# A change to a kernel

A Trainium2 kernel in Tile for eight cores. Each change is traced through the code before it is run; then its result is given, and at the end why.

## The inputs

From the reference program:

~~~python
D_MODEL = 2048
BATCH = 1
SEQ = 1024
DEPTH = 1
DEC_BATCH = 1
DEC_SEQ = 512
PAST_LEN = 128
N_MEM = 256
DIL_PAIRS = ((128, 1), (512, 4), (2048, 16))
N_DIL = 3
A_HEADS = 4
A_HD = 128
A_WIDTH = A_HEADS * A_HD
B_HEADS = 8
Q_LORA = 512
KV_LORA = 512
D_NOPE = 128
D_ROPE = 64
D_V = 128
B_WIDTH = B_HEADS * D_V
ROPE_BASE = 10000.0
Q_BLOCK = 128
C_HEADS = 4
C_HD = 128
C_WIDTH = C_HEADS * C_HD
D_MIX = A_WIDTH + B_WIDTH + C_WIDTH
N_BUCKETS = 32
MAX_DISTANCE = 1024
EPS = 1e-6
NEG = -1e30
IN_SIZES = (N_DIL * A_WIDTH, A_WIDTH, A_WIDTH, A_WIDTH,
            Q_LORA, KV_LORA, D_ROPE, B_WIDTH,
            C_WIDTH, C_WIDTH)
D_IN = sum(IN_SIZES)
kernel_name = 'hybrid_dilated_mla_memory_encoder'
_drawn_inputs = setup_float32
def setup_float32(seed: int = 0) -> dict:
    key = jax.random.key(0)
    ks = jax.random.split(key, 16)
    def w(k, shape, fan_in):
        return jax.random.normal(k, shape, jnp.float32) * (fan_in ** -0.5)
    def gain(k, dim):
        return 1.0 + 0.01 * jax.random.normal(k, (DEPTH, dim), jnp.float32)
    return {
        'x_prompt': jax.random.normal(ks[0], (BATCH, SEQ, D_MODEL), jnp.float32),
        'x_sample': jax.random.normal(ks[1], (DEC_BATCH, DEC_SEQ, D_MODEL), jnp.float32),
        'mem_prompt': jax.random.normal(ks[2], (BATCH, N_MEM, D_MODEL), jnp.float32),
        'mem_sample': jax.random.normal(ks[3], (DEC_BATCH, N_MEM, D_MODEL), jnp.float32),
        'pre_gain': gain(ks[4], D_MODEL),
        'w_in': w(ks[5], (DEPTH, D_MODEL, D_IN), D_MODEL),
        'q_gain': gain(ks[6], Q_LORA),
        'w_uq': w(ks[7], (DEPTH, Q_LORA, B_HEADS * (D_NOPE + D_ROPE)), Q_LORA),
        'kv_gain': gain(ks[8], KV_LORA),
        'w_ukv': w(ks[9], (DEPTH, KV_LORA, B_HEADS * (D_NOPE + D_V)), KV_LORA),
        'mem_gain': gain(ks[10], D_MODEL),
        'w_mem_kv': w(ks[11], (DEPTH, D_MODEL, 2 * C_WIDTH), D_MODEL),
        'w_out': w(ks[12], (DEPTH, D_MIX, D_MODEL), D_MIX),
        'post_gain': gain(ks[13], D_MODEL),
        'rel_bias': 0.5 * jax.random.normal(ks[14], (N_BUCKETS, N_DIL * A_HEADS), jnp.float32),
    }
def setup_float32(seed=0):
    import zlib
    import numpy as np
    out = dict(_drawn_inputs(seed))
    spreads = {}
    factors = {'pre_gain': 4.446, 'q_gain': 8.0, 'kv_gain': 8.0, 'mem_gain': 8.0, 'post_gain': 7.833}
    for name, (base, spread) in spreads.items():
        noise = np.random.default_rng([zlib.crc32(name.encode()), seed]).standard_normal(out[name].shape)
        drawn = base * np.exp(spread * noise) if base else spread * noise
        out[name] = __import__('jax').numpy.asarray(drawn.astype(out[name].dtype))
    for name, factor in factors.items():
        out[name] = (out[name] * factor).astype(out[name].dtype)
    return out
def setup_inputs():
    return {k: jnp.asarray(v).astype(jnp.bfloat16) for k, v in setup_float32(0).items()}
~~~

## The kernel

This version passes the check below. Parts that the changes do not touch are left out, as marked.

~~~python
import numpy as np
import concourse.bass as bass
import concourse.tile as tile
from concourse import mybir
from concourse.kernels.custom_comms.mesh import (
    tile_mesh_allgather_device,
    tile_mesh_alltoall_device,
)
BF = mybir.dt.bfloat16
FH = mybir.dt.float16
F32 = mybir.dt.float32
ACTF = mybir.ActivationFunctionType
ALU = mybir.AluOpType
AX = mybir.AxisListType
GROUPS = [list(range(8))]
EPS = 1e-6
NEG = -1e30
ALL = ("core_a", "core_b", "hbm")
def input_shard_spec():
    return {
        "x_prompt": (None, ALL, None),
        "x_sample": (None, ALL, None),
    }
def _bucket(rel):
    n = abs(int(rel))
    b = 16 if rel > 0 else 0
    if n < 8:
        return b + n
    large = 8 + int(np.float32(np.log(np.float32(n) / np.float32(8)) / np.log(128.0) * 8))
    return b + min(large, 15)
def _onehot():
    oh = np.zeros((33, 9, 512), np.float32)
    for x in range(512):
        d = x - 256
        for i in range(7):
            rel = 4 * d + (i - 3)
            oh[_bucket(rel) if abs(rel) <= 64 else 32, i, x] = 1.0
        oh[_bucket(4 * d) if abs(d) <= 64 else 32, 7, x] = 1.0
        oh[_bucket(4 * d) if d % 4 == 0 else 32, 8, x] = 1.0
    return oh
# ... lines 41 to 57 left out
def kernel(tc, ins, outs):
# ... lines 59 to 61 left out
    w_mem, w_out = ins["w_mem_kv"], ins["w_out"]
    c_oh = nc.inline_tensor(_onehot().astype(ml_dtypes.bfloat16), name="c_oh")
    c_core = nc.inline_tensor(_percore(), name="c_core")
    c_id = nc.inline_tensor(
        np.concatenate([np.eye(128), np.eye(128)[::-1]], 1).astype(np.float16), name="c_id"
    )
    scr = nc.dram_tensor("bias_scr", [8, 10, 512], BF)
    pid = nc.partition_id()
    with (
        tc.tile_pool(name="const", bufs=1) as cst,
        tc.tile_pool(name="keep", bufs=1) as keep,
        tc.tile_pool(name="wch", bufs=4) as wpool,
        tc.tile_pool(name="tmp", bufs=3) as tmp,
        tc.psum_pool(name="ps", bufs=2) as ps,
    ):
        mid_cm = tc.tile_pool(name="mid", bufs=1)
        mid = mid_cm.__enter__()
        flip = [0]
        def evac(out, in_, scale=None):
            flip[0] ^= 1
            if flip[0]:
                nc.scalar.activation(out, in_, ACTF.Copy, scale=1.0 if scale is None else scale)
            elif scale is None:
                nc.vector.tensor_copy(out, in_)
            else:
                nc.vector.tensor_scalar_mul(out, in_, scale)
        def load_x(xp, xs):
            for r in range(4):
                nc.sync.dma_start(
                    xp[r * 32 : (r + 1) * 32, :],
                    ins["x_prompt"][0].rearrange("(m r) d -> r m d", r=4)[r],
                )
                nc.scalar.dma_start(
                    xs[r * 16 : (r + 1) * 16, :],
                    ins["x_sample"][0].rearrange("(m r) d -> r m d", r=4)[r],
                )
        x2 = wpool.tile([128, 4, 2048], BF, name="x2", tag="w")
        xp, xs = x2[:, 0], x2[0:64, 1]
        load_x(xp, xs)
        idj = cst.tile([128, 256], FH, name="idj")
        nc.gpsimd.dma_start(idj[:], c_id[:, :])
        ident, jflip = idj[:, 0:128], idj[:, 128:256]
        gains = cst.tile([128, 40], BF, name="gains")
        with nc.allow_non_contiguous_dma(reason="gain columns"):
            nc.gpsimd.dma_start(gains[:, 0:16], ins["pre_gain"][0].rearrange("(k p) -> p k", p=128))
            nc.gpsimd.dma_start(gains[:, 16:32], ins["mem_gain"][0].rearrange("(k p) -> p k", p=128))
            nc.gpsimd.dma_start(gains[:, 32:36], ins["q_gain"][0].rearrange("(k p) -> p k", p=128))
            nc.gpsimd.dma_start(gains[:, 36:40], ins["kv_gain"][0].rearrange("(k p) -> p k", p=128))
        gf = cst.tile([128, 40], F32, name="gf")
        nc.vector.tensor_copy(gf[:], gains[:])
        percore = cst.tile([128, 385], F32, name="percore")
        nc.gpsimd.dma_start(percore[:], c_core[bass.ds(pid, 1), :, :].squeeze(0))
        cos, sin, hmask = percore[:, 0:192], percore[:, 192:384], percore[:, 384:385]
        ones = cst.tile([128, 128], BF, name="ones")
        nc.vector.memset(ones[:], 1.0)
        mhalf = cst.tile([128, 8], F32, name="mhalf")
        nc.vector.memset(mhalf[:], -0.5)
        def rstd_rows(ss, n, dim, name):
            w = ss.shape[1]
            t = tmp.tile([128, w], F32, name=name + "a")
            nc.vector.tensor_scalar(t[:n], ss[:n], 1.0 / dim, EPS, op0=ALU.mult, op1=ALU.add)
            o = tmp.tile([128, w], F32, name=name + "b")
            nc.gpsimd.tensor_tensor(o[:n], t[:n], mhalf[:n, 0:w], op=ALU.pow)
            return o
        hT = keep.tile([128, 16, 192], FH, name="hT")
        with tc.tile_pool(name="early", bufs=1) as early:
            for src, n, c0 in ((xp, 128, 0), (xs, 64, 128)):
                junk = early.tile([128, 2048], BF, name="junk")
                ss = tmp.tile([128, 1], F32, name="ss")
                nc.scalar.activation(junk[:n], src[:n], ACTF.Square, accum_out=ss[:n])
                rs = rstd_rows(ss, n, 2048, "rs")
                xn = early.tile([128, 2048], FH, name="xn")
                nc.vector.tensor_scalar_mul(xn[:n], src[:n], rs[:n])
                per = 1024 // n
                for k0 in range(0, 16, per):
                    pt = ps.tile([128, 1024], FH, name="pt", tag="T")
# ... lines 138 to 149 left out
            def load_chunk(src3, nk, ncols, name):
                t = wpool.tile([128, nk, ncols], BF, name=name, tag="w", padded_shape=[128, 16, 512] if nk == 16 else None)
                h = nk // 2
                nc.sync.dma_start(t[:, 0:h], src3[:, 0:h])
                nc.sync.dma_start(t[:, h:nk], src3[:, h:nk])
                return t
            win3 = w_in[0].rearrange("(k p) c -> p k c", p=128)
            def proj2(lhs, rhs, nk):
                pj = ps.tile([128, 512], F32, name="pj", tag="J")
                v = pj[:, 0:384].rearrange("p (t n) -> p t n", t=2)
                for t, f in enumerate(lhs):
                    for k in range(nk):
                        nc.tensor.matmul(v[:, t], lhsT=f(k), rhs=rhs[:, k], start=(k == 0), stop=(k == nk - 1))
                return v
            def latent(off, gcol, name):
                w = load_chunk(win3[:, :, off : off + 512], 16, 512, "w" + name)
                raw = early.tile([128, 4, 192], F32, name="raw")
                sq = early.tile([128, 4, 192], BF, name="sq")
                for j in (0, 2):
                    v = proj2([lambda k, t=t: w[:, k, t * 128 : (t + 1) * 128] for t in (j, j + 1)], hT, 16)
                    nc.scalar.activation(sq[:, j : j + 2], v, ACTF.Square)
                    nc.vector.tensor_copy(raw[:, j : j + 2], v)
                pj = ps.tile([128, 512], F32, name="pjs", tag="J")
                for i, (c0, n) in enumerate(((0, 128), (128, 64))):
                    for j in range(4):
                        nc.tensor.matmul(pj[:n, i : i + 1], lhsT=sq[:, j, c0 : c0 + n], rhs=ones[:, 0:1],
                                         start=(j == 0), stop=(j == 3))
                rb = ps.tile([128, 512], F32, name="rb", tag="J")
                for i, (c0, n) in enumerate(((0, 128), (128, 64))):
                    col = tmp.tile([128, 1], F32, name="col")
                    nc.vector.tensor_copy(col[:n], pj[:n, i : i + 1])
                    r = rstd_rows(col, n, 512, "lr")
                    dg = early.tile([128, 128], FH, name="dg")
                    nc.vector.tensor_scalar_mul(dg[:n, :n], ident[:n, :n], r[:n])
                    nc.tensor.matmul(rb[:, c0 : c0 + n], lhsT=ones_h[:n, :], rhs=dg[:n, :n], start=True, stop=True)
                nt = early.tile([128, 4, 192], FH, name="nt" + name)
                for j in range(4):
                    nc.vector.scalar_tensor_tensor(
                        nt[:, j], raw[:, j], gf[:, gcol + j : gcol + j + 1], rb[:, 0:192], op0=ALU.mult, op1=ALU.mult
                    )
                return nt
            ones_h = cst.tile([128, 128], FH, name="ones_h")
            nc.vector.memset(ones_h[:], 1.0)
            sendB = mid.tile([128, 8, 960], FH, name="sendB")
            recvB = mid.tile([128, 8, 960], FH, name="recvB")
            SB = 192 ** -0.5
            ckvn = latent(3584, 36, "ckv")
            cqn = latent(3072, 32, "cq")
            wsm = wpool.tile([128, 4, 2048], BF, name="wsm", tag="w")
            wk = wsm[:, 0].rearrange("p (k t c) -> p k t c", k=16, t=2)
            wks = wsm[:, 1].rearrange("p (k t c) -> p k t c", k=16, t=2)
            wro = wsm[:, 2].rearrange("p (k h c) -> p k h c", k=4, h=8)
            wsw = wsm[:, 3].rearrange("p (k h c) -> p k h c", k=4, h=8)
# ... lines 203 to 206 left out
            def rope(v, scale, dsts, engine_last):
                t1 = early.tile([128, 192], F32, name="t1")
                t2 = early.tile([128, 192], F32, name="t2")
                nc.vector.scalar_tensor_tensor(t1[:], v[:, 0], scale, cos, op0=ALU.mult, op1=ALU.mult)
                nc.vector.scalar_tensor_tensor(t2[:], v[:, 1], scale, sin, op0=ALU.mult, op1=ALU.mult)
                for d in dsts:
                    nc.gpsimd.tensor_tensor(d, t1[:], t2[:], op=ALU.add)
            v = proj2([lambda k: wk[:, k].rearrange("p a b -> p (a b)"),
                       lambda k: wks[:, k].rearrange("p a b -> p (a b)")], hT, 16)
            krt = early.tile([128, 192], FH, name="krt")
# ... lines 217 to 220 left out
            for h in range(8):
                v = proj2([lambda k, o=o: wukv[:, k, h * 256 + o : h * 256 + o + 128] for o in (0, 128)], ckvn, 4)
                evac(sendB[:, h, 192:576].rearrange("p (t n) -> p t n", t=2), v)
            wuq4 = wuq[:].rearrange("p k (h c) -> p k h c", h=8)
            nc.gpsimd.tensor_copy(wsw[:, :, :, 0:32], wuq4[:, :, :, 160:192])
            nc.gpsimd.tensor_copy(wsw[:, :, :, 32:64], wuq4[:, :, :, 128:160])
            for h in range(0, 8, 2):
# ... lines 228 to 235 left out
            mT = wpool.tile([128, 16, 512], FH, name="mT", tag="w")
            for i in range(4):
                mr = early.tile([128, 2048], BF, name="mr")
                srcm = ins["mem_prompt"] if i < 2 else ins["mem_sample"]
                nc.sync.dma_start(mr[:], srcm[0, (i % 2) * 128 : (i % 2) * 128 + 128, :])
                junk = early.tile([128, 2048], BF, name="junk")
                ss = tmp.tile([128, 1], F32, name="ss")
                nc.scalar.activation(junk[:], mr[:], ACTF.Square, accum_out=ss[:])
                rs = rstd_rows(ss, 128, 2048, "rs")
                xn = early.tile([128, 2048], FH, name="xn")
                nc.vector.tensor_scalar_mul(xn[:], mr[:], rs[:])
                for k0 in (0, 8):
                    pt = ps.tile([128, 1024], FH, name="pt", tag="T")
# ... lines 249 to 257 left out
            wm = early.tile([128, 16, 128], BF, name="wm", bufs=1)
            nc.sync.dma_start(wm[:], w_mem[0].rearrange("(k p) c -> p k c", p=128)[:, :, bass.ds(pid * 128, 128)])
            pm = ps.tile([128, 512], F32, name="pm", tag="J")
            for k in range(16):
                nc.tensor.matmul(pm[:], lhsT=wm[:, k], rhs=mT[:, k], start=(k == 0), stop=(k == 15))
            mkv1 = early.tile([128, 512], FH, name="mkv1")
            nc.scalar.activation(mkv1[:], pm[:], ACTF.Copy)
            mkv = mid.tile([128, 8, 512], FH, name="mkv")
            tile_mesh_allgather_device(tc, mkv[:], mkv1[:], "R p f -> S p R f", replica_groups=GROUPS)
            rbt = cst.tile([33, 12], BF, name="rbt")
            nc.vector.memset(rbt[:], NEG)
            nc.gpsimd.dma_start(rbt[0:32, :], ins["rel_bias"][:, :])
            rb8 = cst.tile([33, 3, 2, 4], BF, name="rb8")
# ... lines 271 to 274 left out
            for i in range(9):
                oh = early.tile([33, 512], BF, name="oh", bufs=2)
                nc.gpsimd.dma_start(oh[:], c_oh[:, i, :])
                pb = ps.tile([128, 512], F32, name="pb", tag="J")
                g = 0 if i < 7 else i - 6
                nc.tensor.matmul(pb[:8], lhsT=rb8[:, g].rearrange("p t h -> p (t h)"), rhs=oh[:], start=True, stop=True)
                td = early.tile([8, 512], BF, name="td", bufs=2)
# ... lines 282 to 285 left out
            bg0 = mid.tile([128, 8, 160], BF, name="bg0")
            bg12 = mid.tile([128, 2, 384], BF, name="bg12")
            def toep(dst, slot, x0, w):
                base = scr3[bass.ds(pid, 1), slot, x0 - 127 + 256 : x0 - 127 + 256 + w]
                ap = bass.AP(base.tensor, base.offset, [[1, 128], [1, w]])
                nc.gpsimd.dma_start(dst, ap)
# ... lines 292 to 296 left out
            SA = 128 ** -0.5
            sendA = mid.tile([128, 8, 672], FH, name="sendA")
            recvA = mid.tile([128, 8, 672], FH, name="recvA")
# ... lines 300 to 307 left out
            for g in range(3):
                w = load_chunk(win3[:, :, g * 512 : g * 512 + 512], 16, 512, "wq")
                for j in (0, 2):
                    v = proj2([lambda k, t=t: w[:, k, t * 128 : (t + 1) * 128] for t in (j, j + 1)], hT, 16)
                    for t in (0, 1):
                        h = j + t
                        for c0, n, o in ((0, 32, 0), (128, 16, 64)):
# ... lines 315 to 319 left out
                            )
            tile_mesh_alltoall_device(tc, recvA[:], sendA[:], "R p S f -> S p R f", replica_groups=GROUPS)
        if True:
            att_cm = tc.tile_pool(name="att", bufs=2)
            att = att_cm.__enter__()
            cq = keep.tile([128, 4, 192], FH, name="cq")
            w = load_chunk(win3[:, :, 5184:5696], 16, 512, "wc")
            for j in (0, 2):
                v = proj2([lambda k, t=t: w[:, k, t * 128 : (t + 1) * 128] for t in (j, j + 1)], hT, 16)
                evac(cq[:, j : j + 2], v, SA)
            gate = keep.tile([128, 16, 192], FH, name="gate")
            for off, d in ((2560, 0), (4160, 4), (4672, 8), (5696, 12)):
                w = load_chunk(win3[:, :, off : off + 512], 16, 512, "wg")
                for j in (0, 2):
                    v = proj2([lambda k, t=t: w[:, k, t * 128 : (t + 1) * 128] for t in (j, j + 1)], hT, 16)
                    e = att.tile([128, 2, 192], F32, name="ge", bufs=1)
                    nc.scalar.activation(e[:], v, ACTF.Exp, scale=-1.0)
                    nc.gpsimd.tensor_scalar_add(e[:], e[:], 1.0)
                    nc.vector.reciprocal(e[:], e[:])
                    nc.vector.tensor_tensor(gate[:, d + j : d + j + 2], v, e[:], op=ALU.mult)
            wo3 = w_out[0].rearrange("(k p) c -> p k c", p=128)
            wo = [load_chunk(wo3[:, :, i * 512 : (i + 1) * 512], 16, 512, "wo") for i in range(4)]
            pgain = keep.tile([128, 2048], BF, name="pgain")
            nc.gpsimd.dma_start(pgain[:], ins["post_gain"][0:1, :].to_broadcast([128, 2048]))
            def softmax(S, n, segs, extra=None):
                P = att.tile([128, 1024], FH, name="P")
                ns = len(segs)
                w = segs[0][1]
                nm = tmp.tile([128, ns], F32, name="nm")
                den = tmp.tile([128, ns], F32, name="den")
                rd = tmp.tile([128, ns], F32, name="rd")
                nc.vector.tensor_reduce(nm[:n], S[:n, 0 : ns * w].rearrange("p (s w) -> p s w", s=ns),
                                        axis=AX.X, op=ALU.max, negate=True)
                for i, (s0, sw) in enumerate(segs):
                    nc.scalar.activation(P[:n, s0 : s0 + sw], S[:n, s0 : s0 + sw], ACTF.Exp,
                                         bias=nm[:n, i : i + 1], accum_out=den[:n, i : i + 1])
                nc.vector.reciprocal(rd[:n], den[:n])
                for i, (s0, sw) in enumerate(segs):
                    nc.vector.tensor_scalar_mul(P[:n, s0 : s0 + sw], P[:n, s0 : s0 + sw], rd[:n, i : i + 1])
                return P
            sendOA = att.tile([128, 8, 96], FH, name="sendOA", bufs=1)
            recvOA = att.tile([128, 8, 96], FH, name="recvOA", bufs=1)
            sendOB = att.tile([128, 8, 192], FH, name="sendOB", bufs=1)
            recvOB = att.tile([128, 8, 192], FH, name="recvOB", bufs=1)
            krm = att.tile([128, 8, 192], FH, name="krm", bufs=1)
            nc.vector.tensor_scalar_mul(krm[:], recvB[:, :, 768:960], hmask)
            vB = att.tile([128, 12, 128], FH, name="vB", bufs=1)
            pt = ps.tile([128, 1024], FH, name="pt", tag="T")
# ... lines 368 to 370 left out
            pt = ps.tile([128, 1024], FH, name="pt", tag="T")
            vtmp = att.tile([128, 512], FH, name="vtmp", bufs=1)
            nc.gpsimd.tensor_copy(vtmp[:].rearrange("p (r n) -> p r n", n=64), recvB[:, :, 512:576])
            for t in range(4):
                nc.tensor.transpose(pt[:, t * 128 : (t + 1) * 128], vtmp[:, t * 128 : (t + 1) * 128], ident)
            evac(vB[:, 8:12].rearrange("p a b -> p (a b)"), pt[:, 0:512])
            qns = att.tile([128, 512], FH, name="qns", bufs=1)
            qrs = att.tile([128, 512], FH, name="qrs", bufs=1)
            nc.gpsimd.tensor_copy(qns[:].rearrange("p (r n) -> p r n", n=64), recvB[:, :, 128:192])
            nc.gpsimd.tensor_copy(qrs[:].rearrange("p (r n) -> p r n", n=64), recvB[:, :, 704:768])
            def b_tile(qi, seq):
                S = ps.tile([128, 1024], F32, name="S", tag="S")
                if seq == 0:
                    jobs = [(0, recvB[:, qi, 0:128], recvB[:, qi, 576:704],
                             [(recvB[:, 4 * hh : 4 * hh + 4, 192:320], krm[:, 4 * hh : 4 * hh + 4, 0:128], hh * 512)
                              for hh in range(2)])]
                else:
                    jobs = [(i * 512, qns[:, t * 128 : t * 128 + 128], qrs[:, t * 128 : t * 128 + 128],
                             [(recvB[:, :, 320:384], krm[:, :, 128:192], i * 512)])
                            for i, t in enumerate((qi, qi + 1))]
                for _, qn, qr, ks in jobs:
                    for kn, kr, c0 in ks:
                        nc.tensor.matmul(S[:, c0 : c0 + 512], lhsT=qn, rhs=kn, start=True, stop=False)
                        nc.tensor.matmul(S[:, c0 : c0 + 512], lhsT=qr, rhs=kr, start=False, stop=True)
                P = softmax(S, 128, [(0, 1024)] if seq == 0 else [(0, 512), (512, 512)])
                pt = ps.tile([128, 1024], FH, name="pt", tag="T")
                for k in range(8):
                    nc.tensor.transpose(pt[:, k * 128 : (k + 1) * 128], P[:, k * 128 : (k + 1) * 128], ident)
                PT = att.tile([128, 8, 128], FH, name="PT")
                nc.scalar.activation(PT[:].rearrange("p a b -> p (a b)"), pt[:], ACTF.Copy)
                o = ps.tile([128, 512], F32, name="o", tag="J")
                if seq == 0:
                    for k in range(8):
                        nc.tensor.matmul(o[:, 0:128], lhsT=vB[:, k], rhs=PT[:, k], start=(k == 0), stop=(k == 7))
                    evac(sendOB[:, qi, 0:128], o[:, 0:128])
                else:
                    for i in range(2):
                        for k in range(4):
                            nc.tensor.matmul(o[:, i * 128 : (i + 1) * 128], lhsT=vB[:, 8 + k], rhs=PT[:, 4 * i + k],
                                             start=(k == 0), stop=(k == 3))
                    evac(sendOB[:, 2 * qi : 2 * qi + 4, 128:192],
                         o[:, 0:256].rearrange("p (r n) -> p r n", n=64))
            def rv(c0, n):
                return recvA[:, :, c0 : c0 + n].rearrange("p R (r m) -> p r R m", r=4)
            KV = {}
            for nm_, c0 in (("k", 288), ("v", 480)):
                kp = att.tile([128, 4, 256], FH, name=nm_ + "p", bufs=1)
                ks = att.tile([128, 4, 128], FH, name=nm_ + "s", bufs=1)
# ... lines 419 to 424 left out
            for nm_ in ("k", "v"):
                kp, ks = KV[nm_]
                k2p = att.tile([128, 2, 256], FH, name=nm_ + "2p", bufs=1)
                k2s = att.tile([128, 2, 128], FH, name=nm_ + "2s", bufs=1)
# ... lines 429 to 432 left out
            vw = att.tile([72, 4, 2, 2, 128], FH, name="vw", bufs=1)
            for r in range(4):
                pt = ps.tile([128, 1024], FH, name="pt", tag="T")
# ... lines 436 to 441 left out
            v2 = att.tile([128, 6, 128], FH, name="v2", bufs=1)
            pt = ps.tile([128, 1024], FH, name="pt", tag="T")
# ... lines 444 to 449 left out
            vs = att.tile([128, 4, 128], FH, name="vsT", bufs=1)
            pt = ps.tile([128, 1024], FH, name="pt", tag="T")
# ... lines 452 to 454 left out
            qp = att.tile([128, 3, 2, 256], FH, name="qp", bufs=1)
            qs = att.tile([128, 3, 2, 128], FH, name="qs", bufs=1)
# ... lines 457 to 461 left out
            def qA(g, a, b, seq):
                return qp[:, g, a, b * 128 : b * 128 + 128] if seq == 0 else qs[:, g, a]
            def a_tile(a, b, seq):
                S = ps.tile([128, 1024], F32, name="S", tag="S")
# ... lines 466 to 488 left out
                o = ps.tile([128, 512], F32, name="o", tag="J")
                if seq == 0:
                    P = softmax(S, 128, [(0, 1024)])
                    P2 = att.tile([128, 256], FH, name="P2", bufs=1)
# ... lines 493 to 496 left out
                    pt = ps.tile([128, 1024], FH, name="pt", tag="T")
                    for u in range(4):
                        for i in range(2):
                            c = [0, 144, 288, 512][u] + 72 * i
                            nc.tensor.transpose(pt[:72, (u * 2 + i) * 128 : (u * 2 + i + 1) * 128],
                                                P[:, c : c + 72], ident)
                    PT = att.tile([128, 8, 128], FH, name="PT")
                    nc.scalar.activation(PT[:72].rearrange("p a b -> p (a b)"), pt[:72], ACTF.Copy)
                    pt2 = ps.tile([128, 1024], FH, name="pt", tag="T")
                    for lb in range(2):
                        nc.tensor.transpose(pt2[:, lb * 128 : (lb + 1) * 128], P2[:, lb * 128 : (lb + 1) * 128], ident)
                    PT2 = att.tile([128, 2, 128], FH, name="PT2")
# ... lines 509 to 517 left out
                else:
                    P = softmax(S, 128, [(0, 768)])
                    nc.vector.tensor_tensor(P[:, 512:640], P[:, 512:640], P[:, 640:768], op=ALU.add)
                    pt = ps.tile([128, 1024], FH, name="pt", tag="T")
                    for u in range(5):
                        nc.tensor.transpose(pt[:, u * 128 : (u + 1) * 128], P[:, u * 128 : (u + 1) * 128], ident)
                    PT = att.tile([128, 8, 128], FH, name="PT")
# ... lines 525 to 534 left out
            tile_mesh_alltoall_device(tc, recvOA[:], sendOA[:], "R p S f -> S p R f", replica_groups=GROUPS)
            for qi in range(8):
                b_tile(qi, 0)
            for qi in (0, 2):
                b_tile(qi, 1)
            tile_mesh_alltoall_device(tc, recvOB[:], sendOB[:], "R p S f -> S p R f", replica_groups=GROUPS)
            yT = keep.tile([128, 16, 192], FH, name="yT")
            vC = att.tile([128, 4, 4, 128], FH, name="vC", bufs=1)
            for h in range(4):
                pt = ps.tile([128, 1024], FH, name="pt", tag="T")
# ... lines 545 to 547 left out
            for seq, (c0, n) in enumerate(((0, 128), (128, 64))):
                S = ps.tile([128, 1024], F32, name="S", tag="S")
# ... lines 550 to 552 left out
                P = softmax(S, n, [(h * 256, 256) for h in range(4)])
                pt = ps.tile([128, 1024], FH, name="pt", tag="T")
                for k in range(8):
                    nc.tensor.transpose(pt[:, k * n : (k + 1) * n], P[:n, k * 128 : (k + 1) * 128], ident[:n, :n])
                PT = att.tile([128, 8, 128], FH, name="PT")
                PTf = PT[:].rearrange("p a b -> p (a b)")
                nc.scalar.activation(PTf[:, 0 : 8 * n], pt[:, 0 : 8 * n], ACTF.Copy)
                o = ps.tile([128, 512], F32, name="o", tag="J")
# ... lines 561 to 572 left out
            nc.vector.tensor_tensor(yT[:, 4:12], recvOB[:], gate[:, 4:12], op=ALU.mult)
            att_cm.__exit__(None, None, None)
            mid_cm.__exit__(None, None, None)
            fin_cm = tc.tile_pool(name="fin", bufs=1)
            late = att = fin_cm.__enter__()
            xp = late.tile([128, 2048], BF, name="xpf")
            xs = late.tile([64, 2048], BF, name="xsf")
            load_x(xp, xs)
            finP = late.tile([128, 2048], BF, name="finP")
            finS = late.tile([64, 2048], BF, name="finS")
            gatP = late.tile([128, 8, 2048], BF, name="gatP")
            gatS = late.tile([64, 8, 2048], BF, name="gatS")
            korder = [12, 13, 14, 15, 0, 1, 2, 3, 4, 5, 6, 7, 8, 9, 10, 11]
            for c0, n, x, fin, out_, mm, gat in ((0, 128, xp, finP, outs[0], 32, gatP), (128, 64, xs, finS, outs[1], 16, gatS)):
                halves = []
                ss = tmp.tile([128, 2], F32, name="fss")
                for hf in range(2):
                    S = ps.tile([128, 1024], F32, name="S", tag="S")
# ... lines 591 to 594 left out
                    junk = att.tile([128, 1024], BF, name="fj")
                    nc.scalar.activation(junk[:n], S[:n], ACTF.Square, accum_out=ss[:n, hf : hf + 1])
                    halves.append(S)
                st = tmp.tile([128, 1], F32, name="fst")
                nc.vector.tensor_tensor(st[:n], ss[:n, 0:1], ss[:n, 1:2], op=ALU.add)
                rs = rstd_rows(st, n, 2048, "frs")
                for hf in range(2):
                    t = att.tile([128, 1024], F32, name="ft", bufs=2)
# ... lines 603 to 614 left out
~~~

## The check

Each version is built for the chip and then run in the instruction-level simulator with its race detector on. The run must end, and the outputs must be finite and agree with the reference within bounds. A version can fail by a data race, a semaphore race, a deadlock, NaN or inf, wrong values, a read of memory that it has not written, or a refusal by the build. The simulator fills memory that was never written with NaN and refuses most reads of bytes that still belong to an earlier tile. Tile gives a tile its slot at its first write; tiles of one tag take their slots in the order in which the code first writes them, while other ready work may be reordered; a deadlock over slots is found when the kernel is built.

## Change 1, to the kernel above

~~~diff
--- before.py
+++ after.py
@@ -76,6 +76,8 @@
     ):
         mid_cm = tc.tile_pool(name="mid", bufs=1)
         mid = mid_cm.__enter__()
+        attb_cm = tc.tile_pool(name="attb", bufs=2)
+        attb = attb_cm.__enter__()
         flip = [0]
         def evac(out, in_, scale=None):
             flip[0] ^= 1
@@ -91,26 +93,32 @@
                     xp[r * 32 : (r + 1) * 32, :],
                     ins["x_prompt"][0].rearrange("(m r) d -> r m d", r=4)[r],
                 )
-                nc.scalar.dma_start(
+            for r in range(4):
+                nc.sync.dma_start(
                     xs[r * 16 : (r + 1) * 16, :],
                     ins["x_sample"][0].rearrange("(m r) d -> r m d", r=4)[r],
                 )
-        x2 = wpool.tile([128, 4, 2048], BF, name="x2", tag="w")
+        early_cm = tc.tile_pool(name="early", bufs=1)
+        early = early_cm.__enter__()
+        x2 = early.tile([128, 2, 2048], BF, name="x2", tag="wsm")
         xp, xs = x2[:, 0], x2[0:64, 1]
         load_x(xp, xs)
         idj = cst.tile([128, 256], FH, name="idj")
-        nc.gpsimd.dma_start(idj[:], c_id[:, :])
+        nc.sync.dma_start(idj[:], c_id[:, :])
         ident, jflip = idj[:, 0:128], idj[:, 128:256]
-        gains = cst.tile([128, 40], BF, name="gains")
-        with nc.allow_non_contiguous_dma(reason="gain columns"):
-            nc.gpsimd.dma_start(gains[:, 0:16], ins["pre_gain"][0].rearrange("(k p) -> p k", p=128))
-            nc.gpsimd.dma_start(gains[:, 16:32], ins["mem_gain"][0].rearrange("(k p) -> p k", p=128))
-            nc.gpsimd.dma_start(gains[:, 32:36], ins["q_gain"][0].rearrange("(k p) -> p k", p=128))
-            nc.gpsimd.dma_start(gains[:, 36:40], ins["kv_gain"][0].rearrange("(k p) -> p k", p=128))
+        gains = cst.tile([40, 128], BF, name="gains")
+        g0 = 0
+        for nm, k in (("pre_gain", 16), ("mem_gain", 16), ("q_gain", 4), ("kv_gain", 4)):
+            nc.sync.dma_start(gains[g0 : g0 + k, :], ins[nm][0].rearrange("(k p) -> k p", p=128))
+            g0 += k
+        percore = cst.tile([128, 385], F32, name="percore")
+        nc.sync.dma_start(percore[:], c_core[bass.ds(pid, 1), :, :].squeeze(0))
+        identb = cst.tile([128, 128], BF, name="identb")
+        nc.vector.tensor_copy(identb[:], ident)
+        gT = ps.tile([128, 1024], BF, name="gT", tag="T")
+        nc.tensor.transpose(gT[:, 0:40], gains[:], identb[0:40, 0:40])
         gf = cst.tile([128, 40], F32, name="gf")
-        nc.vector.tensor_copy(gf[:], gains[:])
-        percore = cst.tile([128, 385], F32, name="percore")
-        nc.gpsimd.dma_start(percore[:], c_core[bass.ds(pid, 1), :, :].squeeze(0))
+        nc.vector.tensor_copy(gf[:], gT[:, 0:40])
         cos, sin, hmask = percore[:, 0:192], percore[:, 192:384], percore[:, 384:385]
         ones = cst.tile([128, 128], BF, name="ones")
         nc.vector.memset(ones[:], 1.0)
@@ -124,13 +132,13 @@
             nc.gpsimd.tensor_tensor(o[:n], t[:n], mhalf[:n, 0:w], op=ALU.pow)
             return o
         hT = keep.tile([128, 16, 192], FH, name="hT")
-        with tc.tile_pool(name="early", bufs=1) as early:
+        if True:
             for src, n, c0 in ((xp, 128, 0), (xs, 64, 128)):
-                junk = early.tile([128, 2048], BF, name="junk")
+                junk = early.tile([128, 2048], BF, name="junk", tag="xn", bufs=4)
                 ss = tmp.tile([128, 1], F32, name="ss")
                 nc.scalar.activation(junk[:n], src[:n], ACTF.Square, accum_out=ss[:n])
                 rs = rstd_rows(ss, n, 2048, "rs")
-                xn = early.tile([128, 2048], FH, name="xn")
+                xn = early.tile([128, 2048], FH, name="xn", tag="xn", bufs=4)
                 nc.vector.tensor_scalar_mul(xn[:n], src[:n], rs[:n])
                 per = 1024 // n
                 for k0 in range(0, 16, per):
@@ -163,7 +171,7 @@
                 return v
             def latent(off, gcol, name):
                 w = load_chunk(win3[:, :, off : off + 512], 16, 512, "w" + name)
-                raw = early.tile([128, 4, 192], F32, name="raw")
+                raw = early.tile([128, 4, 192], FH, name="raw" + name)
                 sq = early.tile([128, 4, 192], BF, name="sq")
                 for j in (0, 2):
                     v = proj2([lambda k, t=t: w[:, k, t * 128 : (t + 1) * 128] for t in (j, j + 1)], hT, 16)
@@ -182,7 +190,7 @@
                     dg = early.tile([128, 128], FH, name="dg")
                     nc.vector.tensor_scalar_mul(dg[:n, :n], ident[:n, :n], r[:n])
                     nc.tensor.matmul(rb[:, c0 : c0 + n], lhsT=ones_h[:n, :], rhs=dg[:n, :n], start=True, stop=True)
-                nt = early.tile([128, 4, 192], FH, name="nt" + name)
+                nt = raw
                 for j in range(4):
                     nc.vector.scalar_tensor_tensor(
                         nt[:, j], raw[:, j], gf[:, gcol + j : gcol + j + 1], rb[:, 0:192], op0=ALU.mult, op1=ALU.mult
@@ -190,16 +198,17 @@
                 return nt
             ones_h = cst.tile([128, 128], FH, name="ones_h")
             nc.vector.memset(ones_h[:], 1.0)
+            ob = mid.tile([128, 8, 576], FH, name="ob")
+            sendOA, recvOA = ob[:, :, 0:96], ob[:, :, 96:192]
+            sendOB, recvOB = ob[:, :, 192:384], ob[:, :, 384:576]
             sendB = mid.tile([128, 8, 960], FH, name="sendB")
             recvB = mid.tile([128, 8, 960], FH, name="recvB")
             SB = 192 ** -0.5
             ckvn = latent(3584, 36, "ckv")
             cqn = latent(3072, 32, "cq")
-            wsm = wpool.tile([128, 4, 2048], BF, name="wsm", tag="w")
+            wsm = early.tile([128, 2, 2048], BF, name="wsm", tag="wsm")
             wk = wsm[:, 0].rearrange("p (k t c) -> p k t c", k=16, t=2)
             wks = wsm[:, 1].rearrange("p (k t c) -> p k t c", k=16, t=2)
-            wro = wsm[:, 2].rearrange("p (k h c) -> p k h c", k=4, h=8)
-            wsw = wsm[:, 3].rearrange("p (k h c) -> p k h c", k=4, h=8)
             for t in range(2):
                 nc.sync.dma_start(wk[:, :, t], win3[:, :, 4096:4160])
             nc.gpsimd.tensor_copy(wks[:, :, :, 0:32], wk[:, :, :, 32:64])
@@ -221,6 +230,9 @@
             for h in range(8):
                 v = proj2([lambda k, o=o: wukv[:, k, h * 256 + o : h * 256 + o + 128] for o in (0, 128)], ckvn, 4)
                 evac(sendB[:, h, 192:576].rearrange("p (t n) -> p t n", t=2), v)
+            wsm2 = early.tile([128, 2, 2048], BF, name="wsm2", tag="wsm")
+            wro = wsm2[:, 0].rearrange("p (k h c) -> p k h c", k=4, h=8)
+            wsw = wsm2[:, 1].rearrange("p (k h c) -> p k h c", k=4, h=8)
             wuq4 = wuq[:].rearrange("p k (h c) -> p k h c", h=8)
             nc.gpsimd.tensor_copy(wsw[:, :, :, 0:32], wuq4[:, :, :, 160:192])
             nc.gpsimd.tensor_copy(wsw[:, :, :, 32:64], wuq4[:, :, :, 128:160])
@@ -235,14 +247,14 @@
             tile_mesh_alltoall_device(tc, recvB[:], sendB[:], "R p S f -> S p R f", replica_groups=GROUPS)
             mT = wpool.tile([128, 16, 512], FH, name="mT", tag="w")
             for i in range(4):
-                mr = early.tile([128, 2048], BF, name="mr")
+                mr = early.tile([128, 2048], BF, name="mr", tag="xn", bufs=4)
                 srcm = ins["mem_prompt"] if i < 2 else ins["mem_sample"]
-                nc.sync.dma_start(mr[:], srcm[0, (i % 2) * 128 : (i % 2) * 128 + 128, :])
-                junk = early.tile([128, 2048], BF, name="junk")
+                nc.gpsimd.dma_start(mr[:], srcm[0, (i % 2) * 128 : (i % 2) * 128 + 128, :])
+                junk = early.tile([128, 2048], BF, name="junk", tag="xn", bufs=4)
                 ss = tmp.tile([128, 1], F32, name="ss")
                 nc.scalar.activation(junk[:], mr[:], ACTF.Square, accum_out=ss[:])
                 rs = rstd_rows(ss, 128, 2048, "rs")
-                xn = early.tile([128, 2048], FH, name="xn")
+                xn = early.tile([128, 2048], FH, name="xn", tag="xn", bufs=4)
                 nc.vector.tensor_scalar_mul(xn[:], mr[:], rs[:])
                 for k0 in (0, 8):
                     pt = ps.tile([128, 1024], FH, name="pt", tag="T")
@@ -256,14 +268,14 @@
                         op=ALU.mult,
                     )
             wm = early.tile([128, 16, 128], BF, name="wm", bufs=1)
-            nc.sync.dma_start(wm[:], w_mem[0].rearrange("(k p) c -> p k c", p=128)[:, :, bass.ds(pid * 128, 128)])
+            nc.gpsimd.dma_start(wm[:], w_mem[0].rearrange("(k p) c -> p k c", p=128)[:, :, bass.ds(pid * 128, 128)])
             pm = ps.tile([128, 512], F32, name="pm", tag="J")
             for k in range(16):
                 nc.tensor.matmul(pm[:], lhsT=wm[:, k], rhs=mT[:, k], start=(k == 0), stop=(k == 15))
             mkv1 = early.tile([128, 512], FH, name="mkv1")
             nc.scalar.activation(mkv1[:], pm[:], ACTF.Copy)
             mkv = mid.tile([128, 8, 512], FH, name="mkv")
-            tile_mesh_allgather_device(tc, mkv[:], mkv1[:], "R p f -> S p R f", replica_groups=GROUPS)
+            tile_mesh_allgather_device(tc, mkv[:], mkv1[:], "R p f -> S p R f", replica_groups=GROUPS, stream="mem")
             rbt = cst.tile([33, 12], BF, name="rbt")
             nc.vector.memset(rbt[:], NEG)
             nc.gpsimd.dma_start(rbt[0:32, :], ins["rel_bias"][:, :])
@@ -319,30 +331,12 @@
                                 SA,
                             )
             tile_mesh_alltoall_device(tc, recvA[:], sendA[:], "R p S f -> S p R f", replica_groups=GROUPS)
+        early_cm.__exit__(None, None, None)
         if True:
             att_cm = tc.tile_pool(name="att", bufs=2)
             att = att_cm.__enter__()
-            cq = keep.tile([128, 4, 192], FH, name="cq")
-            w = load_chunk(win3[:, :, 5184:5696], 16, 512, "wc")
-            for j in (0, 2):
-                v = proj2([lambda k, t=t: w[:, k, t * 128 : (t + 1) * 128] for t in (j, j + 1)], hT, 16)
-                evac(cq[:, j : j + 2], v, SA)
-            gate = keep.tile([128, 16, 192], FH, name="gate")
-            for off, d in ((2560, 0), (4160, 4), (4672, 8), (5696, 12)):
-                w = load_chunk(win3[:, :, off : off + 512], 16, 512, "wg")
-                for j in (0, 2):
-                    v = proj2([lambda k, t=t: w[:, k, t * 128 : (t + 1) * 128] for t in (j, j + 1)], hT, 16)
-                    e = att.tile([128, 2, 192], F32, name="ge", bufs=1)
-                    nc.scalar.activation(e[:], v, ACTF.Exp, scale=-1.0)
-                    nc.gpsimd.tensor_scalar_add(e[:], e[:], 1.0)
-                    nc.vector.reciprocal(e[:], e[:])
-                    nc.vector.tensor_tensor(gate[:, d + j : d + j + 2], v, e[:], op=ALU.mult)
-            wo3 = w_out[0].rearrange("(k p) c -> p k c", p=128)
-            wo = [load_chunk(wo3[:, :, i * 512 : (i + 1) * 512], 16, 512, "wo") for i in range(4)]
-            pgain = keep.tile([128, 2048], BF, name="pgain")
-            nc.gpsimd.dma_start(pgain[:], ins["post_gain"][0:1, :].to_broadcast([128, 2048]))
             def softmax(S, n, segs, extra=None):
-                P = att.tile([128, 1024], FH, name="P")
+                P = attb.tile([128, 1024], FH, name="P")
                 ns = len(segs)
                 w = segs[0][1]
                 nm = tmp.tile([128, ns], F32, name="nm")
@@ -357,25 +351,21 @@
                 for i, (s0, sw) in enumerate(segs):
                     nc.vector.tensor_scalar_mul(P[:n, s0 : s0 + sw], P[:n, s0 : s0 + sw], rd[:n, i : i + 1])
                 return P
-            sendOA = att.tile([128, 8, 96], FH, name="sendOA", bufs=1)
-            recvOA = att.tile([128, 8, 96], FH, name="recvOA", bufs=1)
-            sendOB = att.tile([128, 8, 192], FH, name="sendOB", bufs=1)
-            recvOB = att.tile([128, 8, 192], FH, name="recvOB", bufs=1)
-            krm = att.tile([128, 8, 192], FH, name="krm", bufs=1)
+            krm = attb.tile([128, 8, 192], FH, name="krm", bufs=1)
             nc.vector.tensor_scalar_mul(krm[:], recvB[:, :, 768:960], hmask)
-            vB = att.tile([128, 12, 128], FH, name="vB", bufs=1)
+            vB = attb.tile([128, 12, 128], FH, name="vB", bufs=1)
             pt = ps.tile([128, 1024], FH, name="pt", tag="T")
             for R in range(8):
                 nc.tensor.transpose(pt[:, R * 128 : (R + 1) * 128], recvB[:, R, 384:512], ident)
             evac(vB[:, 0:8].rearrange("p a b -> p (a b)"), pt[:])
             pt = ps.tile([128, 1024], FH, name="pt", tag="T")
-            vtmp = att.tile([128, 512], FH, name="vtmp", bufs=1)
+            vtmp = attb.tile([128, 512], FH, name="vtmp", bufs=1)
             nc.gpsimd.tensor_copy(vtmp[:].rearrange("p (r n) -> p r n", n=64), recvB[:, :, 512:576])
             for t in range(4):
                 nc.tensor.transpose(pt[:, t * 128 : (t + 1) * 128], vtmp[:, t * 128 : (t + 1) * 128], ident)
             evac(vB[:, 8:12].rearrange("p a b -> p (a b)"), pt[:, 0:512])
-            qns = att.tile([128, 512], FH, name="qns", bufs=1)
-            qrs = att.tile([128, 512], FH, name="qrs", bufs=1)
+            qns = attb.tile([128, 512], FH, name="qns", bufs=1)
+            qrs = attb.tile([128, 512], FH, name="qrs", bufs=1)
             nc.gpsimd.tensor_copy(qns[:].rearrange("p (r n) -> p r n", n=64), recvB[:, :, 128:192])
             nc.gpsimd.tensor_copy(qrs[:].rearrange("p (r n) -> p r n", n=64), recvB[:, :, 704:768])
             def b_tile(qi, seq):
@@ -396,7 +386,7 @@
                 pt = ps.tile([128, 1024], FH, name="pt", tag="T")
                 for k in range(8):
                     nc.tensor.transpose(pt[:, k * 128 : (k + 1) * 128], P[:, k * 128 : (k + 1) * 128], ident)
-                PT = att.tile([128, 8, 128], FH, name="PT")
+                PT = attb.tile([128, 8, 128], FH, name="PT")
                 nc.scalar.activation(PT[:].rearrange("p a b -> p (a b)"), pt[:], ACTF.Copy)
                 o = ps.tile([128, 512], F32, name="o", tag="J")
                 if seq == 0:
@@ -410,6 +400,28 @@
                                              start=(k == 0), stop=(k == 3))
                     evac(sendOB[:, 2 * qi : 2 * qi + 4, 128:192],
                          o[:, 0:256].rearrange("p (r n) -> p r n", n=64))
+            for qi in range(8):
+                b_tile(qi, 0)
+            for qi in (0, 2):
+                b_tile(qi, 1)
+            tile_mesh_alltoall_device(tc, recvOB, sendOB, "R p S f -> S p R f", replica_groups=GROUPS)
+            cq = keep.tile([128, 4, 192], FH, name="cq")
+            w = load_chunk(win3[:, :, 5184:5696], 16, 512, "wc")
+            for j in (0, 2):
+                v = proj2([lambda k, t=t: w[:, k, t * 128 : (t + 1) * 128] for t in (j, j + 1)], hT, 16)
+                evac(cq[:, j : j + 2], v, SA)
+            gate = keep.tile([128, 16, 192], FH, name="gate")
+            for off, d in ((2560, 0), (4160, 4), (4672, 8), (5696, 12)):
+                w = load_chunk(win3[:, :, off : off + 512], 16, 512, "wg")
+                for j in (0, 2):
+                    v = proj2([lambda k, t=t: w[:, k, t * 128 : (t + 1) * 128] for t in (j, j + 1)], hT, 16)
+                    e = attb.tile([128, 2, 192], F32, name="ge", bufs=1)
+                    nc.scalar.activation(e[:], v, ACTF.Exp, scale=-1.0)
+                    nc.gpsimd.tensor_scalar_add(e[:], e[:], 1.0)
+                    nc.vector.reciprocal(e[:], e[:])
+                    nc.vector.tensor_tensor(gate[:, d + j : d + j + 2], v, e[:], op=ALU.mult)
+            wo3 = w_out[0].rearrange("(k p) c -> p k c", p=128)
+            wo = [load_chunk(wo3[:, :, i * 512 : (i + 1) * 512], 16, 512, "wo") for i in range(4)]
             def rv(c0, n):
                 return recvA[:, :, c0 : c0 + n].rearrange("p R (r m) -> p r R m", r=4)
             KV = {}
@@ -500,7 +512,7 @@
                             c = [0, 144, 288, 512][u] + 72 * i
                             nc.tensor.transpose(pt[:72, (u * 2 + i) * 128 : (u * 2 + i + 1) * 128],
                                                 P[:, c : c + 72], ident)
-                    PT = att.tile([128, 8, 128], FH, name="PT")
+                    PT = attb.tile([128, 8, 128], FH, name="PT")
                     nc.scalar.activation(PT[:72].rearrange("p a b -> p (a b)"), pt[:72], ACTF.Copy)
                     pt2 = ps.tile([128, 1024], FH, name="pt", tag="T")
                     for lb in range(2):
@@ -521,7 +533,7 @@
                     pt = ps.tile([128, 1024], FH, name="pt", tag="T")
                     for u in range(5):
                         nc.tensor.transpose(pt[:, u * 128 : (u + 1) * 128], P[:, u * 128 : (u + 1) * 128], ident)
-                    PT = att.tile([128, 8, 128], FH, name="PT")
+                    PT = attb.tile([128, 8, 128], FH, name="PT")
                     nc.scalar.activation(PT[:, 0:5].rearrange("p a b -> p (a b)"), pt[:, 0:640], ACTF.Copy)
                     for u in range(5):
                         nc.tensor.matmul(o[:, 0:128], lhsT=(vs[:, u] if u < 4 else v2[:, 4 + a]), rhs=PT[:, u],
@@ -532,12 +544,7 @@
                     a_tile(a, b, 0)
             for a in range(2):
                 a_tile(a, 0, 1)
-            tile_mesh_alltoall_device(tc, recvOA[:], sendOA[:], "R p S f -> S p R f", replica_groups=GROUPS)
-            for qi in range(8):
-                b_tile(qi, 0)
-            for qi in (0, 2):
-                b_tile(qi, 1)
-            tile_mesh_alltoall_device(tc, recvOB[:], sendOB[:], "R p S f -> S p R f", replica_groups=GROUPS)
+            tile_mesh_alltoall_device(tc, recvOA, sendOA, "R p S f -> S p R f", replica_groups=GROUPS)
             yT = keep.tile([128, 16, 192], FH, name="yT")
             vC = att.tile([128, 4, 4, 128], FH, name="vC", bufs=1)
             for h in range(4):
@@ -554,7 +561,7 @@
                 pt = ps.tile([128, 1024], FH, name="pt", tag="T")
                 for k in range(8):
                     nc.tensor.transpose(pt[:, k * n : (k + 1) * n], P[:n, k * 128 : (k + 1) * 128], ident[:n, :n])
-                PT = att.tile([128, 8, 128], FH, name="PT")
+                PT = attb.tile([128, 8, 128], FH, name="PT")
                 PTf = PT[:].rearrange("p a b -> p (a b)")
                 nc.scalar.activation(PTf[:, 0 : 8 * n], pt[:, 0 : 8 * n], ACTF.Copy)
                 o = ps.tile([128, 512], F32, name="o", tag="J")
@@ -570,11 +577,14 @@
                     y_ = yT[:, h, c0 : c0 + 4 * n].rearrange("p (a s m) -> p s a m", a=2, s=2)
                     i_ = recvOA[:, 2 * h : 2 * h + 2, o_ : o_ + 2 * n].rearrange("p s (a m) -> p s a m", a=2)
                     nc.vector.tensor_tensor(y_, i_, g_, op=ALU.mult)
-            nc.vector.tensor_tensor(yT[:, 4:12], recvOB[:], gate[:, 4:12], op=ALU.mult)
+            nc.vector.tensor_tensor(yT[:, 4:12], recvOB, gate[:, 4:12], op=ALU.mult)
             att_cm.__exit__(None, None, None)
+            attb_cm.__exit__(None, None, None)
             mid_cm.__exit__(None, None, None)
             fin_cm = tc.tile_pool(name="fin", bufs=1)
-            late = att = fin_cm.__enter__()
+            late = fin_cm.__enter__()
+            pgain = late.tile([128, 2048], BF, name="pgain")
+            nc.sync.dma_start(pgain[:], ins["post_gain"][0:1, :].to_broadcast([128, 2048]))
             xp = late.tile([128, 2048], BF, name="xpf")
             xs = late.tile([64, 2048], BF, name="xsf")
             load_x(xp, xs)
@@ -592,14 +602,14 @@
                         for i, k in enumerate(korder):
                             nc.tensor.matmul(S[:n, q * 512 : (q + 1) * 512], lhsT=yT[:, k, c0 : c0 + n],
                                              rhs=wo[hf * 2 + q][:, k], start=(i == 0), stop=(i == 15))
-                    junk = att.tile([128, 1024], BF, name="fj")
+                    junk = late.tile([128, 1024], BF, name="fj")
                     nc.scalar.activation(junk[:n], S[:n], ACTF.Square, accum_out=ss[:n, hf : hf + 1])
                     halves.append(S)
                 st = tmp.tile([128, 1], F32, name="fst")
                 nc.vector.tensor_tensor(st[:n], ss[:n, 0:1], ss[:n, 1:2], op=ALU.add)
                 rs = rstd_rows(st, n, 2048, "frs")
                 for hf in range(2):
-                    t = att.tile([128, 1024], F32, name="ft", bufs=2)
+                    t = late.tile([128, 1024], F32, name="ft", bufs=2)
                     sl = slice(hf * 1024, hf * 1024 + 1024)
                     nc.vector.scalar_tensor_tensor(t[:n], halves[hf][:n], rs[:n], pgain[:n, sl], op0=ALU.mult, op1=ALU.mult)
                     nc.gpsimd.tensor_tensor(fin[:n, sl], t[:n], x[:n, sl], op=ALU.add)
~~~

### Trace

1. Inventory, in diff order.
   - Pool `attb` (bufs=2) opens after `mid` and before `early`.
   - `load_x` puts all eight loads on sync.
   - `early` becomes a manual pool. `x2` becomes `[128,2,2048]` there, tag "wsm".
   - `idj`, `gains` and `percore` load on sync. `gains` is `[40,128]`, transposed through `gT` (PSUM tag T) into `gf`.
   - `junk`, `xn` and `mr` share tag "xn", bufs=4.
   - `raw` becomes fp16, one per latent, and `nt = raw`.
   - `ob` in `mid` holds all four OA/OB buffers.
   - `wsm` is split into `wsm` and `wsm2`.
   - `mr` and `wm` load on gpsimd. The allgather gains `stream="mem"`.
   - P, PT, krm, vB, vtmp, qns, qrs and ge move to `attb`.
   - B attention and its exchange precede cq, gate, wo and A attention. `pgain` moves to `fin`.

2. Gains. Old: `gains[p,k] = src[k*128+p]`. New row `g0+k` holds `src[k*128 : k*128+128]`, with g0 = 0, 16, 32, 36, ending at 40. All 40 rows are written before `nc.tensor.transpose(gT[:, 0:40], gains[:], identb[0:40, 0:40])`. K is 40 on both operands and the output is `[128,40]`, so column k of `gf` holds the same values. The callers' gcol of 32 and 36 still match.

3. Is that transpose legal? Data, identity and `gT` are all bf16. The Trainium skill's PSUM page says a transpose writes 2-byte elements in aligned pairs at unit step; 40 is even and starts at 0. VectorE then reads PSUM and writes fp32 SBUF. `identb` is written by `tensor_copy(identb[:], ident)` first. `gT` is 2048 bytes, one bank, inside T's existing slots: T 2 + J 2 + S 4 = 8 banks. Closed.

4. Tag "wsm", one slot of 8192 bytes. `x2` is read by Square and by the `xn` multiply of both trips. `wsm` is first written by the `wk` DMA, after those reads. `wsm2` is first written after the `proj2` that reads `wk`/`wks`. Does anything read an old view after a later tile claims the slot? `xp`/`xs` are reloaded in `fin`; `wk` is last read by the k-rope projection. `wsw` is written by the two copies from `wuq4`, following its definition. The writer and readers of `wro` are in left-out lines, so they are not judged.

5. Tag "xn", four slots. First stage: junk 0, xn 1, junk 2, xn 3. Memory trips 0 to 3 then take three tiles each, `mr`, `junk` and `xn`, from the same four slots as these come free. Each trip holds at most three, and `junk` has no reader. Could gpsimd stall on a `mr` DMA in front of the pow that frees its slot? `mr` of trip 1 takes a slot whose earlier user comes earlier in program order. `mr` of trip 2 likewise takes a slot of an earlier tile, and any pow that this tile's release needs is earlier in program order. No cycle.

6. `nt = raw`. The write is `nt[:, j]` from `raw[:, j]`, the same bytes at the same index, one element for one element in a single instruction. `sq` was taken from PSUM `v`, not from `raw`, so the norm does not see the overwrite. `raw` is now named per latent, so `cqn` does not need the slot of `ckvn` while `wukv` projections read it. The fp16 rounding is of the kind `nt` already had. `rb` is the only PSUM tensor operand.

7. `ob`, 8×576×2 = 9216 bytes. Columns 0:96, 96:192, 192:384, 384:576 are disjoint. `sendOB` is filled: trips qi = 0..7 write `[qi, 0:128]`; qi = 0 and 2 write ranks 0..3 and 4..7 at 128:192. The slot exists from the first `sendOB` write, ahead of the exchange. OB traffic and the A tiles' `sendOA` writes may overlap in time but touch different bytes. Dropping `[:]` leaves views of the same three dimensions.

8. Order of the printed exchanges: recvB, mkv, recvA, OB, OA, the same on every core. B reads `recvB`, `krm`, `vB`, `qns` and `qrs`, all written before it. `cq` and `gate` are read only later. Is `stream="mem"` a parameter the helper accepts, and are its semaphores separate? The helper's body is not printed; this stays open as a risk.

9. Weight slots: wc takes one, the four wg loads follow, then the four wo loads take theirs as each wg is consumed. The wo tiles live to the end and no later load uses tag "w". No cycle. The dropped `x2` and `wsm` only remove users.

10. Space, in bytes. Const about 3392, tmp about 1248, wch 65536. `mid`: 9216 + 30720 + 8192 + 2560 + 1536 + 21504 = 73728. `attb`: P 4096, krm 3072, vB 3072, vtmp/qns/qrs 3072, PT 4096, ge 1536 = 18944. `early` visible: 8192 + 16384 + 4608 + 1792 + 384 + 4096 + 1024 + 4096 = 40576. `keep`: hT 6144 of 19968 is written by then.

11. With slots taken at first write, the early phase with all of `attb` is 3392 + 1248 + 6144 + 65536 + 73728 + 18944 + 40576 = 209568, under 212992 (208 KiB, the SBUF page's usable figure). If every `keep` tile were reserved from the start it would be 223392, over. First-write slots favour the smaller figure. Attention phase: `att` keeps about 26112, so 3392 + 1248 + 19968 + 65536 + 73728 + 18944 + 26112 = 208928, which fits. The 4096 of `pgain` in `keep` would have made 213024, so its move matters.

12. Pool closing: `early` closes before `att` opens; then `att`, `attb`, `mid`, in stack order. `fin` tiles take freed bytes behind releases. `pgain` is loaded before the `ft` use. `fj` and `ft` come from `late`. All four visible PT sites moved to `attb`, so the tag stays one. The rest of `a_tile` is partly left out.

13. Weighing. No wrong value, unwritten read or slot cycle follows from the printed lines. The riskiest new access is the reuse of the single "wsm" slot, closed by the order in which `x2`, `wsm` and `wsm2` are written and last read. The remaining doubts are space under full reservation (a build refusal) and the unseen stream argument. The forecast is a pass.

Verdict before the run: it passes the check (chance of passing: 70 in 100).

### Result

The version was refused by the build.

~~~text
ValueError: Not enough space for pool "early" with 39.625 kb per partition, max_allocated=0 in MemoryType.SB. There was 29.3125 kb per partition left
Pool allocated at kernel.py:120
~~~

## Trying a fix

Step 11's over-limit case is real: `early` needs 39.625 KiB (step 10's 40576 bytes), with 30016 left after full `keep` and `attb` reservations. A repair must free 10560 bytes; unused `yT` and `gate` reservations supply 12288 without giving up `attb`'s separate space.

~~~diff
--- before.py
+++ after.py
@@ -132,5 +132,5 @@
             nc.gpsimd.tensor_tensor(o[:n], t[:n], mhalf[:n, 0:w], op=ALU.pow)
             return o
-        hT = keep.tile([128, 16, 192], FH, name="hT")
+        hT = keep.tile([128, 16, 192], FH, name="hT", tag="hT")
         if True:
             for src, n, c0 in ((xp, 128, 0), (xs, 64, 128)):
@@ -411,5 +411,5 @@
                 v = proj2([lambda k, t=t: w[:, k, t * 128 : (t + 1) * 128] for t in (j, j + 1)], hT, 16)
                 evac(cq[:, j : j + 2], v, SA)
-            gate = keep.tile([128, 16, 192], FH, name="gate")
+            gate = att.tile([128, 16, 192], FH, name="gate", bufs=1)
             for off, d in ((2560, 0), (4160, 4), (4672, 8), (5696, 12)):
                 w = load_chunk(win3[:, :, off : off + 512], 16, 512, "wg")
@@ -546,5 +546,5 @@
                 a_tile(a, 0, 1)
             tile_mesh_alltoall_device(tc, recvOA, sendOA, "R p S f -> S p R f", replica_groups=GROUPS)
-            yT = keep.tile([128, 16, 192], FH, name="yT")
+            yT = keep.tile([128, 16, 192], FH, name="yT", tag="hT")
             vC = att.tile([128, 4, 4, 128], FH, name="vC", bufs=1)
             for h in range(4):
~~~

`keep` falls to 7680 bytes, leaving 42304 for `early`'s 40576. `att` grows to about 32256 after `early` closes, within the same 42304. The gate projections are the last printed readers of `hT` and precede every `yT` write; `gate` is last read before `att` closes. The new risks are a left-out late reader of `hT` and a wait of `gate` on early tiles. The unseen collective stream may still hide a race. A pass is likely. Chance of passing: 77 in 100.

The patched version passed the check.

The build now accepts the kernel and the check passes, so the patch cures the space fault; it was not run on a chip. `attb` stays separate from `early`. It gives up independent bytes: `gate` may wait for tiles of `early`, and the first `yT` write waits for the last read of `hT`. The three hunks ran together, so none is proven alone. By the figures both moves are needed: each frees 6144 of the 10560 bytes. Moving `cq` to `att` like `gate` would free 1536 bytes more in `keep`, but that was not tried, and the readers of `cq` are in left-out lines.

## Why change 1 failed

A pool takes its whole footprint when it is placed, as the message shows: `keep` and `attb` count in full beside `early`, written or not. Step 10's sums taken that way leave 30176 bytes, within 160 of the 30016 that the message reports. Before the change, `att` opened only after the `with` of `early` had ended, so the attention tiles were never added to the early ones, and `early` itself was smaller.

On a chip. The build refuses this version, so no program exists and nothing reaches a chip.

The trace in hindsight. Step 11 went wrong. It computed the deciding total, "it would be 223392, over", and then set it aside with "First-write slots favour the smaller figure". That applied the rule for choosing a slot inside a pool to the size of the pool itself, which was not checked. The step was also inconsistent: it charged `attb` in full, though its tiles are first written late, but `keep` only for `hT`.

The printed order showed it: `keep` and `attb` are both open when `early_cm.__enter__()` runs, and `early` grew from 31360 (its old tags, same shapes) to 40576. Step 13 kept the space doubt only as a remainder and ranked it below a pass. Step 8 left `stream="mem"` open; the patched version keeps it unchanged and passes, so it is no second fault. Step 10's sum for `early` was exact.

To carry over. When a change opens a later phase's pool before an earlier phase's pool closes, add every open pool at its full footprint, tags times slots, including tiles written only later; the rule that a slot is given at first write does not reduce a pool's size.
